# A change to a kernel

A Trainium2 kernel in Tile. Each change is traced through the code before it is run; then its result is given, and at the end why.

## The inputs

From the reference program:

~~~python
D_MODEL = 1024
BATCH = 1
SEQ = 2048
DEPTH = 2
CONV_WIDTH = D_MODEL // 2
CONV_HEADS = 8
CONV_K = 3
POOL_WIDTH = D_MODEL // 2
POOL_WINDOWS = (2, 4, 8, 16)
POOL_GROUPS = len(POOL_WINDOWS)
POOL_GROUP_DIM = POOL_WIDTH // POOL_GROUPS
MIX_WIDTH = CONV_WIDTH + POOL_WIDTH
IN_COLS = 4 * CONV_WIDTH + 2 * POOL_WIDTH
NORM_EPS = 1e-6
kernel_name = "hybrid_shortconv_pool_parallel_adaln"
_drawn_inputs = setup_inputs
def setup_inputs(seed: int = 0) -> dict:
    key = jax.random.key(seed)
    ks = jax.random.split(key, 12)
    f32 = jnp.float32
    x = jax.random.normal(ks[0], (BATCH, SEQ, D_MODEL), f32)
    c = jax.random.normal(ks[1], (BATCH, D_MODEL), f32)
    w_ada = jax.random.normal(ks[2], (DEPTH, D_MODEL, 3 * D_MODEL), f32) * D_MODEL ** -0.5
    b_ada = 0.01 * jax.random.normal(ks[3], (DEPTH, 3 * D_MODEL), f32)
    g_pre = 1.0 + 0.02 * jax.random.normal(ks[4], (DEPTH, D_MODEL), f32)
    w_in = jax.random.normal(ks[5], (DEPTH, D_MODEL, IN_COLS), f32) * D_MODEL ** -0.5
    w_conv = jax.random.normal(ks[6], (DEPTH, CONV_K, CONV_WIDTH), f32) * CONV_K ** -0.5
    w_pool = jax.random.normal(ks[7], (DEPTH, POOL_GROUPS, POOL_GROUP_DIM, POOL_GROUP_DIM), f32) * POOL_GROUP_DIM ** -0.5
    pool_scale = 1.0 + 0.1 * jax.random.normal(ks[8], (DEPTH, POOL_WIDTH), f32)
    w_out = jax.random.normal(ks[9], (DEPTH, MIX_WIDTH, D_MODEL), f32) * MIX_WIDTH ** -0.5
    g_post = 1.0 + 0.02 * jax.random.normal(ks[10], (DEPTH, D_MODEL), f32)
    return {"x": x, "c": c, "w_ada": w_ada, "b_ada": b_ada, "g_pre": g_pre, "w_in": w_in,
            "w_conv": w_conv, "w_pool": w_pool, "pool_scale": pool_scale,
            "w_out": w_out, "g_post": g_post}
def setup_inputs(seed=0):
    import zlib
    import numpy as np
    out = dict(_drawn_inputs(seed))
    spreads = {}
    factors = {'b_ada': 2.823, 'g_post': 3.656}
    for name, (base, spread) in spreads.items():
        noise = np.random.default_rng([zlib.crc32(name.encode()), seed]).standard_normal(out[name].shape)
        drawn = base * np.exp(spread * noise) if base else spread * noise
        out[name] = __import__('jax').numpy.asarray(drawn.astype(out[name].dtype))
    for name, factor in factors.items():
        out[name] = (out[name] * factor).astype(out[name].dtype)
    return out
~~~

## The kernel

This version passes the check below. Parts that the changes do not touch are left out, as marked.

~~~python
from contextlib import ExitStack, contextmanager
import concourse.bass as bass
import concourse.tile as tile
from concourse import mybir
from concourse._compat import with_exitstack
F32 = mybir.dt.float32
F32R = mybir.dt.float32r
AF = mybir.ActivationFunctionType
ALU = mybir.AluOpType
P = 128
D = 1024
T = 2048
DEPTH = 2
KT = D // P
KH = KT // 2
HS = 512
# ... lines 17 to 19 left out
NCG = 4
# ... lines 21 to 26 left out
EXTRA = (2, 6)
@with_exitstack
def trunk(ctx: ExitStack, tc: tile.TileContext, xt, c, wada, vec, rcp, win, wupt, wpool, wout, out):
    nc = tc.nc
    const = ctx.enter_context(tc.tile_pool(name="const", bufs=1))
    slots = ctx.enter_context(tc.tile_pool(name="slots", bufs=1))
    held = {}
    @contextmanager
    def working(t, r, n, w, v):
        with ExitStack() as st:
            for name, bufs in (("t", t), ("r", r), ("l", n), ("w", w), ("v", v)):
                if bufs:
                    held[name] = st.enter_context(tc.tile_pool(name=name + str(t), bufs=bufs, reuse_waits="tile"))
# ... lines 40 to 42 left out
    psa = ctx.enter_context(tc.tile_pool(name="psa", bufs=2, space=bass.MemoryType.PSUM))
    def tmp(name, dtype=F32):
        return held["t"].tile([P, HALO + TB], dtype, tag="t", name=name)
    def half(name, dtype=F32):
        return held["r"].tile([P, HS], dtype, tag="r", name=name)
    def landing(name, dtype=F32):
        return held["l"].tile([P, HS], dtype, tag="l", name=name)
    def slot(i, shape, name, dtype=F32R):
        return slots.tile(shape, dtype, tag=f"q{i}", name=name)
# ... lines 52 to 54 left out
        return psa.tile([P, HS], F32, tag="aux", name=name)
# ... lines 56 to 69 left out
        nc.gpsimd.memset(hz[l], 0.0)
        nc.gpsimd.memset(hu[l], 0.0)
    wu = {
        (l, g): dram.tile([P, KT, P], F32, name=f"wu{l}_{g}") for l in range(DEPTH) for g in range(NCG)
    }
    x1 = [dram.tile([P, KT, TB], F32, name=f"x1_{b}") for b in range(NB)]
    yin = {(l, b): dram.tile([P, KT, TB], F32, name=f"yin{l}_{b}") for l in range(DEPTH) for b in range(NB)}
    late = [dram.tile([P, KH, 3, HS], F32, name=f"late{n}") for n in range(DEPTH * NB)]
    sums = {
        (l, n): dram.tile([P, 2, 4, KH * P], F32R, name=f"sums{l}_{n}") for l in range(DEPTH) for n in range(3 * NCG)
    }
    ysp = {
        (l, b): dram.tile([P, KT, TB], F32, name=f"ysp{l}_{b}") for l in range(DEPTH) for b in range(NB)
    }
    epsc = const.tile([P, 1], F32, name="epsc")
    nc.vector.memset(epsc, EPS)
    E2, E1 = 0.7, 1.22
    class Work:
        def __init__(self):
            self.q = []
        def run(self, us):
            while us > 0 and self.q:
                try:
                    c = next(self.q[0])
                except StopIteration:
                    self.q.pop(0)
                    continue
                if c is None:
                    break
                us -= c
            return us
        def drain(self):
# ... lines 102 to 140 stand in the diff
            nc.scalar.copy(hi, src)
        else:
            e_hi.tensor_copy(hi, src)
        e_lo.tensor_tensor(lo, src, hi.bitcast(F32), op=ALU.subtract)
    class Weights:
        def __init__(self, src, places, raw=None):
            self.src, self.places, self.raws, self.ws = src, places, {}, {}
            self.raw = raw or (lambda: held["w"].tile([P, HS], F32, tag="w", name="raw"))
            self.loaded = self.highs = self.settled = 0
        def load(self, upto):
            while self.loaded < min(upto, len(self.src)):
                m = self.loaded
                self.raws[m] = self.raw()
                nc.sync.dma_start(self.raws[m].rearrange("p (a b) -> p a b", b=P), self.src[m])
                self.loaded += 1
        def high(self, upto):
            self.load(upto)
            while self.highs < min(upto, len(self.src)):
                m = self.highs
                self.ws[m] = slot(self.places[m % len(self.places)], [P, 2, KH, P], "ws")
                nc.scalar.copy(self.ws[m][:, 0], self.raws[m].rearrange("p (a b) -> p a b", b=P))
                self.highs += 1
        def settle(self, upto):
            us = 0
            self.high(upto)
            while self.settled < min(upto, len(self.src)):
                m = self.settled
                t, raw = self.ws[m], self.raws.pop(m).rearrange("p (a b) -> p a b", b=P)
                nc.vector.tensor_tensor(t[:, 1], raw, t[:, 0].bitcast(F32), op=ALU.subtract)
                self.settled += 1
                us += E2
            return us
    def load_first(src, dst, raw, defer):
        raw = raw.rearrange("p (a b) -> p a b", b=P)
        nc.sync.dma_start(raw, src)
        parts = [
            lambda n=n: split(raw[:, n * KH : (n + 1) * KH], dst[n][:, 0], dst[n][:, 1], nc.scalar, nc.gpsimd)
# ... lines 178 to 180 left out
        defer.append(parts[1])
# ... lines 182 to 197 left out
    def ada_task(l, j):
        w = []
        def load():
            for n in range(2):
                w.append(landing("adaw"))
# ... lines 203 to 219 left out
    def rsqrt_steps(ps, n, r):
        v = half("rs_v")[:, :n]
        a = half("rs_a")[:, :n]
        nc.scalar.activation(a, ps, AF.Ln, bias=epsc)
        nc.scalar.activation(v, ps, AF.Identity, bias=epsc)
# ... lines 225 to 228 left out
    def rsqrt_short(ps, n, r, between=None):
        for i, _ in enumerate(rsqrt_steps(ps, n, r)):
            if i == 0 and between is not None:
                between()
        return r
    def mean_split(acc):
        ah, al = half("ah", F32R), half("al", F32R)
        split(acc, ah, al, nc.scalar, nc.vector)
        return ah, al
    def mean_mm(parts):
        ps = aux("ps_stat")
        for i in range(2):
            nc.tensor.matmul(ps, lhsT=ones, rhs=parts[i], start=i == 0, stop=i == 1)
        return ps
    def add_square(accs, s, src):
        if s not in accs:
            accs[s] = half("acc")
            nc.scalar.activation(accs[s], src, AF.Square)
            return 0
        q = half("sq")
        nc.scalar.activation(q, src, AF.Square)
        nc.vector.tensor_tensor(accs[s], accs[s], q, op=ALU.add)
        return E2
    def x_src(l, k, o, n):
        if l == 0:
            return xt[k * P : (k + 1) * P, o : o + n]
        return x1[o // TB][:, k, o % TB : o % TB + n]
    def x_pair(l, q, o, n):
        if l == 0:
            return xt[2 * q * P : 2 * (q + 1) * P, o : o + n].rearrange("(k p) t -> p k t", p=P)
        return x1[o // TB][:, 2 * q : 2 * q + 2, o % TB : o % TB + n]
    def out_dst(k, o, n, m=1):
        return out[k * P : (k + m) * P, o : o + n]
    xstat = {}
    ry = {}
    def x_stat_task(b, s, k, accs, later):
        t = []
        def load():
            t.append(landing("xin"))
            nc.sync.dma_start(t[0], x_src(0, k, b * TB + s * HS, HS))
        def steps():
            first = s not in accs
            if first:
                accs[s] = half("acc")
            q = accs[s] if first else half("sq")
            nc.scalar.activation(q, t[0], AF.Square)
            yield None
            if not first:
                nc.vector.tensor_tensor(accs[s], accs[s], q, op=ALU.add)
                yield E2
            if k == KT - 1:
                yield from stat_steps(accs.pop(s), (0, b, s), later)
        return load, steps, E2 * ((k > 0) + (k == KT - 1))
    def stat_steps(acc, key, later):
        ah, al = half("ah", F32R), half("al", F32R)
        nc.scalar.copy(ah, acc)
        yield None
        nc.vector.tensor_tensor(al, acc, ah.bitcast(F32), op=ALU.subtract)
        later(3, lambda: xstat.update({key: mean_mm((ah, al))}))
        yield E2
    def prenorm_hi(hi, l, k, u, r):
        nc.vector.scalar_tensor_tensor(u, u, apre[:, l, k : k + 1], r, op0=ALU.mult, op1=ALU.mult)
        nc.scalar.activation(hi, u, AF.Identity, bias=mod[:, l, k : k + 1])
    def prenorm_lo(hi, lo, l, k, u):
        nc.vector.scalar_tensor_tensor(lo, u, mod[:, l, k : k + 1], hi.bitcast(F32), op0=ALU.add, op1=ALU.subtract)
    PASSES = ((0, 0), (0, 1), (1, 0))
    def mm_k(ws, ps, rhs, k, first, last, passes=PASSES, end=(1, 0)):
        for wi, ri in passes:
            for s in range(len(ps)):
                nc.tensor.matmul(
                    ps[s],
                    lhsT=ws[k // KH][:, wi, k % KH, :],
                    rhs=rhs(k, ri, s),
                    start=first and (wi, ri) == PASSES[0],
                    stop=last and (wi, ri) == end,
                )
    wp = {}
    def load_wpool(l):
        wp[l] = const.tile([P, NCG, P], F32, tag="wp", name="wp")
        nc.sync.dma_start(wp[l], wpool[l])
    def mix_task(l, g, n, later):
        raw = []
        def load():
            raw.append(landing("wupt"))
            nc.sync.dma_start(raw[0].rearrange("p (a b) -> p a b", b=P), wupt[l, g][:, n * KH : (n + 1) * KH])
        def steps():
            ps = aux("ps_wu")
            for k in range(KH):
                o = slice(k * P, (k + 1) * P)
                nc.tensor.matmul(ps[:, o], lhsT=raw[0][:, o], rhs=wp[l][:, g, :], start=True, stop=True)
            def keep():
                t = half("wk")
                nc.scalar.copy(t, ps)
                nc.gpsimd.dma_start(wu[l, g][:, n * KH : (n + 1) * KH], t.rearrange("p (a b) -> p a b", b=P))
            later(1, keep)
            yield 0.3
        return load, steps, 0.3
    PAIRS = [(kind, i) for i in range(NCG) for kind in ("P", "A", "B")]
    COL = {"ua": UA, "ba": BA, "ca": CA, "ga": GA, "up": UP, "gp": GP}
    PAIR_OF = {"A": ("ua", "ca"), "P": ("up", "gp"), "B": ("ba", "ga")}
# ... lines 329 to 342 stand in the diff
        def steps():
            r0, r1 = [t.bitcast(F32) for t in rs]
            x, xh = pair(half("s13", F32R)), pair(half("s13h", F32R))
            xf = x.bitcast(F32)
            tt = nc.vector.tensor_tensor
            a21, a11, a22, a12 = r0[:, 0], r0[:, 1], r1[:, 0], r1[:, 1]
            tt(xf[:, 0], a21, a22, op=ALU.add)
            tt(xf[:, 1], a11, a21, op=ALU.subtract)
            tt(r0[:, 1], xf[:, 0], a11, op=ALU.subtract)
            tt(r1[:, 1], a12, r0[:, 1], op=ALU.subtract)
            yield 4 * 0.4
            yield None
            nc.scalar.copy(xh, xf)
            for t in rs:
                nc.scalar.copy(t[:, 0], t.bitcast(F32)[:, 1])
            yield None
            tt(x, xf, xh.bitcast(F32), op=ALU.subtract)
            for t in rs:
                tt(t[:, 1], t.bitcast(F32)[:, 1], t.bitcast(F32)[:, 0], op=ALU.subtract)
            dst = sums[l, n]
            nc.gpsimd.dma_start(dst[:, 0, 0:4:2, cols].bitcast(F32), xh.bitcast(F32))
            nc.gpsimd.dma_start(dst[:, 1, 0:4:2, cols].bitcast(F32), xf)
            for m in range(2):
                nc.gpsimd.dma_start(dst[:, :, 1 + 2 * m, cols].bitcast(F32), rs[m].bitcast(F32))
            yield E2 + 0.8
        return load, steps, E2 + 2.4
    START_ORDER = [("ua", 0), ("ua", 1)] + [(kind, i) for i in range(2) for kind in ("ca", "ba", "ga")]
    START_ORDER += [(kind, i) for i in range(2) for kind in ("up", "gp")]
    START_ORDER += [(kind, i) for i in range(2, NCG) for kind in ("ua", "up", "ca", "gp", "ba", "ga")]
    IN_ORDER = [(kind, i) for i in range(NCG) for kind in ("ua", "up", "ca", "gp", "ba", "ga")]
    def windows(l, b, g, u):
        nc.vector.tensor_copy(hu[l][:, g, :], u[:, TB : TB + HALO])
        cur, w = u, 1
        while w < WINDOWS[g]:
            nxt = tmp("win")
# ... lines 378 to 382 left out
        if b == 0:
            e = half("edge")[:, :HALO]
# ... lines 385 to 400 left out
    class Later:
        def __init__(self):
            self.now, self.q = 0, []
        def __call__(self, n, f):
            self.q.append((self.now + n, f))
# ... lines 406 to 411 left out
        def flush(self):
            while self.q:
                self.tick()
    def in_phase(l, b, hrhs, tasks, later, started, yplaces, wplaces):
# ... lines 416 to 418 left out
        def put_y(k, t, o, n):
            for h in halves(o, n):
                d = y[k][h // HS] = slot(yplaces[k][h // HS], [P, 2, HS], "y")
                nc.scalar.copy(d[:, 0], t[:, h - o : h - o + HS])
# ... lines 423 to 427 left out
        def use_up(g, o, n, pss):
            u = tmp("u")
            nc.vector.tensor_copy(u[:, :HALO], hu[l][:, g, :])
            for h, ps in zip(halves(o, n), pss):
                nc.scalar.copy(u[:, HALO + h : HALO + h + HS], ps)
            yield 0.2
            us[g] = yield from windows(l, b, g, u)
        def use_gp(g, o, n, pss):
            m = us[g]
            sg = tmp("sgp")[:, :TB]
# ... lines 438 to 443 left out
        def use_ua(i, o, n, pss):
            if o == 0:
                usb[i] = tmp("ua")
            for h, ps in zip(halves(o, n), pss):
                nc.scalar.copy(usb[i][:, h : h + HS], ps)
            yield None
        def use_ca(i, o, n, pss):
            if o == 0:
                zt[i] = tmp("z")
                ct[i] = tmp("cv")
# ... lines 454 to 466 left out
        def use_ga(i, o, n, pss):
            t = ct[i][:, o : o + n]
            sg = tmp("sga")[:, :n]
# ... lines 470 to 476 left out
        order = START_ORDER
        pss, wss, other_half = started
        first = len(wss)
        work = Work()
        mixes = [mix_task(l, 0, n, later) for n in range(2)]
        for load, _, _ in mixes:
            load()
        ws = Weights([w_src(l, *order[n], h) for n in range(first, len(order)) for h in range(2)], wplaces)
        uses = [use[order[n][0]](order[n][1], 0, HS, [pss[n]]) for n in range(first)]
        for _ in range(5):
            next(other_half)
        next(uses[0])
        next(uses[1])
        next(uses[2])
        for _ in other_half:
            pass
        for steps in uses:
            for _ in steps:
                pass
        for part in (range(0, 3), range(3, first)):
            ps1 = {n: bank("ps_in") for n in part} if part[0] == 0 else {}
            for n, k in [(n, k) for k in range(KT) for n in part] if ps1 else [(n, k) for n in part for k in range(KT)]:
                if n not in ps1:
                    ps1[n] = bank("ps_in")
                    work.run(5)
                if n == 4 and k == 0:
                    for _, steps, _ in mixes:
                        for _ in steps():
                            pass
                mm_k(wss[n], [ps1[n]], lambda k, ri, s_: hrhs(k, ri, 1), k, k == 0, k == KT - 1)
                if part[0]:
                    later.tick()
                    work.run(0.6)
                if k == KT - 1:
                    kind, i = order[n]
                    work.q.append(use[kind](i, HS, HS, [ps1[n]]))
                if n == 4 and k == KT - 1:
                    ws.load(2)
                if n == 5 and k == KT - 1:
                    ws.high(1)
                    ws.load(3)
                if n == 6:
                    if k == 3:
                        ws.settle(1)
# ... lines 521 to 527 stand in the diff
            m = 2 * (n - first)
            for k in range(KT):
                mm_k([ws.ws[m], ws.ws[m + 1]], ps, hrhs, k, k == 0, k == KT - 1)
                later.tick()
                free = 1.25
                hh = m + k // KH
                if k % KH == 0:
                    ws.high(hh + 3)
                    ws.load(hh + 5)
                if k % KH == 1:
                    free -= ws.settle(hh + 3)
                free = work.run(free)
                if free > 0:
                    bg.run(free + 1)
            work.q.append(use[kind](i, 0, TB, ps))
        work.drain()
        bg.drain()
        later.flush()
        return lambda k: y[k]
    PRODUCTS = (
        ("A11", "B11"), ("S2", "T2"), ("S3", "T3"), ("S1", "T1"), ("A12", "B21"), ("A22", "T4"), ("S4", "B22"),
    )
    EARLY = ("B11", "T2", "T3", "T1")
# ... lines 551 to 557 stand in the diff
        ct = {}
        nm = 7 * len(PAIRS)
        pos = {"load": 0, "high": 0, "settle": 0}
        def load(upto):
            while pos["load"] < min(upto, nm):
                m = pos["load"]
                n, (a, _) = m // 7, PRODUCTS[m % 7]
                kind, i = PAIRS[n]
                if a in SUM:
                    ops[m] = slot(ring[m % len(ring)], [P, 2, KH, P], "ws")
                    nc.gpsimd.dma_start(ops[m].rearrange("p a b c -> p a (b c)"), sums[l, n][:, :, SUM[a]])
                else:
                    row, part = QUARTER[a]
                    raws[m] = held["w"].tile([P, HS], F32, tag="w", name="raw")
                    nc.sync.dma_start(
                        raws[m].rearrange("p (a b) -> p a b", b=P), w_src(l, PAIR_OF[kind][row], i, part)
                    )
                pos["load"] += 1
        def high(upto):
            load(upto)
            while pos["high"] < min(upto, nm):
                m = pos["high"]
                if m in raws:
                    ops[m] = slot(ring[m % len(ring)], [P, 2, KH, P], "ws")
                    nc.scalar.copy(ops[m][:, 0], raws[m].rearrange("p (a b) -> p a b", b=P))
                pos["high"] += 1
        def settle(upto):
            us = 0
            high(upto)
            while pos["settle"] < min(upto, nm):
                m = pos["settle"]
                if m in raws:
                    raw = raws.pop(m).rearrange("p (a b) -> p a b", b=P)
                    nc.vector.tensor_tensor(ops[m][:, 1], raw, ops[m][:, 0].bitcast(F32), op=ALU.subtract)
# ... lines 592 to 595 left out
            if k == NCG - 1:
                kept[k] = t
            else:
                nc.gpsimd.dma_start(yin[l, b][:, k], t)
        lo = slice(0, HS)
        hi = slice(HS, TB)
        mult, add = ALU.mult, ALU.add
        tt = nc.vector.tensor_tensor
        def after_a(i, z, second, v, d):
            tt(second[:, hi], v, second[:, hi], op=mult)
            nc.vector.tensor_copy(hz[l][:, i, :], z[:, TB : TB + 2])
            ct[i] = tmp("cv")[:, :TB]
            yield E2 + 0.1
            yield from conv(l, i, ct[i], z, 0, TB)
        def after_b(i, t, second, v):
            tt(t[:, hi], v, t[:, hi], op=mult)
            yield E2
            tt(t, t, second, op=mult)
            put_y(i, t)
            yield E1
        def after_p(i, u, second):
            pd = yield from windows(l, b, i, u)
            pool_gate(l, i, pd, second)
            put_y(NCG + i, pd)
            yield E1
        mix = Work()
        load(LOAD)
        high(HIGH)
        settle(SETTLE)
        for f in fills[:4]:
            f[0]()
        for f in fills[:4]:
# ... lines 628 to 634 stand in the diff
                z = tmp("z")
                nc.vector.tensor_copy(z[:, :2], hz[l][:, i, :])
                second = z[:, 2 : 2 + TB]
            else:
                second = tmp("second")[:, :TB]
            if kind == "P":
                u = tmp("u")
                nc.vector.tensor_copy(u[:, :HALO], hu[l][:, i, :])
            a = c = d = v = None
            for p, (_, hn) in enumerate(PRODUCTS):
                m = 7 * n + p
                load(m + 1 + LOAD)
                ps = bank("ps_in") if p < 4 else (a, c, d)[p - 4]
                for k in range(KH):
                    for wi, ri in PASSES:
                        nc.tensor.matmul(
                            ps, lhsT=ops[m][:, wi, k, :], rhs=h[hn][k][:, ri, :],
                            start=p < 4 and k == 0 and (wi, ri) == (0, 0), stop=k == KH - 1 and (wi, ri) == (1, 0),
                            skip_group_check=p > 3,
                        )
                later.tick()
                free = 2.5
                if n == 0:
                    if p in (0, 1):
                        for f in fills[4 + 4 * p : 8 + 4 * p]:
                            f[1]()
                            free -= E2
                        for f in fills[8 + 4 * p : 12 + 4 * p]:
# ... lines 663 to 669 stand in the diff
                high(m + 1 + HIGH)
                if p == 0:
                    a = ps
                    v = held["v"].tile([P, HS], F32, tag="v", name="v")
                    nc.scalar.copy(v, a)
                elif p == 1:
                    tt(v, ps, v, op=add)
                    free -= E2
                elif p == 2:
                    c = ps
                    tt(second[:, hi], c, v, op=add)
                    free -= E2
                elif p == 3:
                    d = ps
                    tt(second[:, hi], d, second[:, hi], op=add)
                    free -= E2
                elif p == 4 and kind == "P":
                    nc.scalar.copy(u[:, HALO : HALO + HS], a)
                elif p == 5:
                    tt(second[:, lo], c, v, op=add)
                    free -= E2
                    if kind == "A":
                        tt(second[:, lo], a, second[:, lo], op=mult)
                        free -= E2
                    else:
                        nc.scalar.activation(second, second, AF.Silu)
                    if kind == "B":
                        mix.drain()
                        t = ct[i]
                        tt(t[:, lo], a, t[:, lo], op=mult)
                        free -= E2
                elif p == 6:
                    if kind == "P":
                        tt(u[:, HALO + HS :], d, v, op=add)
                        mix.q.append(after_p(i, u, second))
                    else:
                        tt(v, d, v, op=add)
                        mix.q.append(after_a(i, z, second, v, d) if kind == "A" else after_b(i, t, second, v))
                    free -= E2
                free = mix.run(free)
                if (n or p > 3) and n < len(PAIRS) - 1:
                    bg.run(max(free, 0.1))
                if n == len(PAIRS) - 2 and p == 6:
                    bg.drain()
        mix.drain()
        later.flush()
# ... lines 716 to 719 left out
    def y_fills(l, b, yplaces):
        y = [[None] * NH for _ in range(KT)]
        raws = {}
        def load(k, s):
            raws[k, s] = landing("yraw")
            nc.sync.dma_start(raws[k, s], yin[l, b][:, k, s * HS : (s + 1) * HS])
        def settle(k, s, kept):
            t = y[k][s] = slot(yplaces[k][s], [P, 2, HS], "y")
            src = kept[k][:, s * HS : (s + 1) * HS] if k in kept else raws.pop((k, s))
            split(src, t[:, 0], t[:, 1], nc.scalar, nc.vector)
        return y, load, settle
    def out_phase(l, b, y, nl, nb, ws, hplaces, lplaces):
        log_exp()
        h = {name: [None] * KH for name in EARLY + LATE}
# ... lines 734 to 736 left out
        accs = {}
        def place(k, name, it):
            h[name][k] = slot(next(it), [P, 2, HS], "h")
            return h[name][k]
        def settle(t, raw):
            split(raw, t[:, 0], t[:, 1], nc.scalar, nc.vector)
        def operands(k):
            xs = []
            def load():
                for kk in (k, k + KH):
                    xs.append(tmp("xin")[:, :TB])
                    nc.sync.dma_start(xs[-1], x_src(nl, kk, nb * TB, TB))
            def steps():
                a, c = xs
                sh = lambda kk: mod[:, nl, kk : kk + 1]
                for t, kk in ((c, k + KH), (a, k)):
# ... lines 753 to 755 left out
                r1, r3, r2 = [half(n) for n in ("r1", "r3", "r2")]
                nc.scalar.activation(c, c, AF.Identity, bias=sh(k + KH))
# ... lines 758 to 761 left out
                nc.scalar.copy(t1[:, 0], r1)
# ... lines 763 to 767 left out
                nc.scalar.copy(t2[:, 0], r2)
                nc.scalar.copy(t3[:, 0], r3)
# ... lines 770 to 780 left out
                for t, raw in ((t2, r2), (t3, r3)):
                    tt(t[:, 1], raw, t[:, 0].bitcast(F32), op=ALU.subtract)
                    yield E2
            return load, steps, 0
        def evict(j, ps):
            for s in range(NH):
                t = half("yg")
                nc.scalar.activation(t, ps[s], AF.Copy, scale=gg[:, l, j : j + 1])
                nc.gpsimd.dma_start(ysp[l, b][:, j, s * HS : (s + 1) * HS], t)
                first = s not in accs
                if first:
                    accs[s] = half("acc")
                q = accs[s] if first else half("sq")
                nc.scalar.activation(q, ps[s], AF.Square)
                yield None
                if not first:
                    tt(accs[s], accs[s], q, op=ALU.add)
                    yield E2
        def norm():
            for s in range(NH):
                yield from rsqrt_steps(xstat.pop((nl, nb, s)), HS, rn[:, s * HS : (s + 1) * HS])
        rn = tmp("rn")[:, :TB]
        work = Work()
        work.q.append(norm())
        ops = [operands(k) for k in range(KH)]
        ops[0][0]()
        nl_ = 0
        for j in range(KT):
            ps = [bank("ps_out") for _ in range(NH)]
            for n, k in enumerate(range(KT) if j else OUT_ORDER):
                hh = 2 * j + n // KH
                mm_k([ws.ws[2 * j], ws.ws[2 * j + 1]], ps, lambda k, ri, s: y[k][s][:, ri], k, n == 0, n == KT - 1)
                free = 1.25
                if n % KH == 0:
                    ws.high(hh + 3)
                    ws.load(hh + 5)
                if n % KH == 1:
                    free -= ws.settle(hh + 3)
                if n == 6 and j < KH:
                    work.q.append(ops[j][1]())
                    if j + 1 < KH:
                        ops[j + 1][0]()
                work.run(free)
# ... lines 824 to 827 left out
        def fill(n, name, k, it=iter(lplaces)):
            p = next(it)
            def load():
                spare[name, k] = landing("late")
                nc.sync.dma_start(spare[name, k], spill[:, k, n])
            def fin():
                t = h[name][k] = slot(p, [P, 2, HS], "h")
                settle(t, spare.pop((name, k)))
            return load, fin
        fills = [fill(n, name, k) for n, name in enumerate(LATE) for k in range(KH)]
        st = {}
        def opening(p):
# ... lines 840 to 842 left out
            if p == 1:
                st["parts"] = [mean_split(accs.pop(s)) for s in range(NH)]
            if p == 3:
                st["mean"] = [mean_mm(parts) for parts in st["parts"]]
                for s in range(NH):
                    ry[l, b, s] = rsqrt_short(st["mean"][s], HS, half("ry"))
        return h, fills, opening
    def finish_tasks(l, b, later):
        accs = {}
        def task(s, k):
            e = []
            def load():
                e.extend([landing("fin"), landing("fin")])
                nc.sync.dma_start(e[0], ysp[l, b][:, k, s * HS : (s + 1) * HS])
                nc.sync.dma_start(e[1], x_src(l, k, b * TB + s * HS, HS))
            def steps():
# ... lines 859 to 866 left out
                first = s not in accs
                if first:
                    accs[s] = half("xacc")
                q = accs[s] if first else e[0]
# ... lines 871 to 873 left out
                if not first:
                    nc.vector.tensor_tensor(accs[s], accs[s], q, op=ALU.add)
                    yield E2
                if k == KT - 1:
                    yield from stat_steps(accs.pop(s), (l + 1, b, s), later)
            return load, steps, E2 * (2 + (l + 1 < DEPTH) * ((k > 0) + (k == KT - 1)))
        return [task(s, k) for s in range(NH) for k in range(KT)]
    def out_last(l, b, y, ws, spare):
# ... lines 882 to 891 left out
        wide = lambda name, n: tmp(name)[:, :D].rearrange("p (a b) -> p a b", b=n)
        xs0 = []
        for part, (po, n) in enumerate(((0, HS), (HS, HS // 2), (HS + HS // 2, HS // 2))):
            o = n0 + po
            if part == 0:
                yg = [wide("yg", n) for _ in range(4)]
            else:
                yg = [half("yg").rearrange("p (a b) -> p a b", b=n) for _ in range(4)]
            acc = half("yacc")[:, :n]
            xs = []
            pst = aux("ps_stat")[:, :n]
            for j in range(KT):
# ... lines 904 to 907 left out
                for i, k in enumerate(OUT_ORDER if part or j == 0 else range(KT)):
                    if part == 0 and i % KH == 1:
                        ws.settle(2 * j + i // KH + 3)
# ... lines 911 to 914 left out
                    if part == 2 and j == KT - 1 and i == 5:
                        nc.tensor.matmul(pst, lhsT=onesf, rhs=acc, start=True, stop=False)
                if j == 0 and pending:
                    pending.pop()()
                if part == 0 and j == 3:
                    for q in range(4):
                        xs.append(slot(spare[q], [P, 2, n], "xl", F32) if q < 3 else wide("xl", n))
                        nc.sync.dma_start(xs[q], x_pair(l, q, o, n))
                if part == 2 and j == KT - 1:
                    sq = half("sq")[:, :n]
                    nc.scalar.activation(sq, ps, AF.Square)
                    nc.tensor.matmul(pst, lhsT=onesf, rhs=sq, start=False, stop=True)
                elif j == 0:
                    nc.scalar.activation(acc, ps, AF.Square)
                else:
                    sq = half("sq")[:, :n]
                    nc.scalar.activation(sq, ps, AF.Square)
                    nc.vector.tensor_tensor(acc, acc, sq, op=ALU.add)
# ... lines 933 to 936 left out
                if part and j == 3:
                    for q in range(2):
                        t = slot(spare[(2 * (part - 1) + q) % 3], [P, KH, n], "xl", F32)
                        nc.sync.dma_start(t, x1[b][:, 4 * q : 4 * q + 4, po : po + n])
                        xs += [t[:, :2], t[:, 2:]]
            def fin(yg=yg, xs=xs, pst=pst, part=part, acc=acc, n=n, o=o):
                if part < 2:
                    nc.tensor.matmul(pst, lhsT=onesf, rhs=acc, start=True, stop=True)
                r = rsqrt_short(pst, n, half("ry")[:, :n])
                finish(yg, n, o, xs, r)
            pending.append(fin)
        pending.pop()()
    def start(l):
# ... lines 950 to 953 left out
        ct = tmp("c")[:1, :D]
# ... lines 955 to 958 left out
        def load_xs(s, i):
            for q in (2 * i, 2 * i + 1):
                xs[s].append(slot(16 + 2 * s + 8 * i + q % 2, [P, 2, HS], f"x{s}{q}", F32))
# ... lines 962 to 966 left out
        def squares(s, i):
            q = sqs[s]
            e = nc.gpsimd if s else nc.vector
            for k in range(4 * i, 4 * i + 4):
                q.append(half("sq"))
# ... lines 972 to 998 left out
        def load_group(n):
            kind, i = START_ORDER[n]
            wt_ = lambda: tmp("w3", F32R)[:, :D].rearrange("p (a b c) -> p a b c", b=KH, c=P)
            place = ((32, 33), (34, None), (None, None), (20, 21), (28, 29), (22, 23), (30, 31))[n]
            dst = [wt_() if q is None else slot(q, [P, 2, KH, P], "w4") for q in place]
            raw = slot((18, 19, 26, 27)[n - 2], [P, D], "raw", F32) if 2 <= n < 6 else tmp("raw")[:, :D]
            return load_first(win[l, COL[kind] + i], dst, raw, defer)
# ... lines 1006 to 1011 left out
        wt = tmp("wt")[:, :HS]
# ... lines 1013 to 1034 left out
        r = tmp("rn")[:, :HS]
# ... lines 1036 to 1038 left out
        pss.append(aux("ps_in7"))
# ... lines 1040 to 1043 left out
        for n in range(KT):
# ... lines 1045 to 1050 left out
            for g in ((1,), (2, 3), (4, 5), (6,), (), (), (), ())[n]:
                wss.append(load_group(g))
            for _ in range((1, 1, 1, 2, 2, 0, 0, 0)[n]):
                defer.pop(0)()
# ... lines 1055 to 1071 left out
            h0_mm(range(len(wss)), n, his)
            if n == KT - 2:
                parts = half("ah", F32R), half("al", F32R)
                split(sqs[1][3], *parts, nc.scalar, nc.gpsimd)
                st = mean_mm(parts)
        h_lo(0, KT - 1)
        h0_mm(range(len(wss)), KT - 1, los)
        r = tmp("rn")[:, :HS]
        rsqrt_short(st, HS, r)
        def other_half():
            for k in range(KT):
                h_hi(1, k, r)
                if k > 0:
                    h_lo(1, k - 1)
                yield
            h_lo(1, KT - 1)
        return hrhs, (pss, wss, other_half())
    blocks = [(l, b) for l in range(DEPTH) for b in range(NB)]
    PLACED = [(k, n) for k in OUT_ORDER for n in range(NH)]
    E = mybir.EngineType
    yplaces = [[16 + 2 * k, 17 + 2 * k] for k in range(KT)]
    yorder = [p for two in yplaces for p in two]
    wplaces = [32, 33, 34]
    hplaces = list(range(16))
    units = [(n, u) for n in range(3 * NCG) for u in range(2)]
    mine = lambda kinds: [(n, u) for n, u in units if PAIRS[n][0] in kinds]
    def out_weights(l, places, raw=None):
        return Weights([wout[l, j][:, n * KH : (n + 1) * KH] for j in range(KT) for n in range(2)], places, raw)
    with working(9, 4, 4, 3, 0):
        with tc.manual_schedule(engines={E.DVE, E.PE, E.Activation}):
            hrhs, started = start(0)
        with tc.manual_schedule():
            later = Later()
# ... lines 1105 to 1113 stand in the diff
            y0 = in_phase(0, 0, hrhs, tasks, later, started, yplaces, wplaces)
            y = [y0(k) for k in range(KT)]
    with working(5, 8, 6, 3, 2), tc.manual_schedule():
        ws = out_weights(0, wplaces)
        ws.load(3)
        ws.settle(2)
        for n, (l, b) in enumerate(blocks[1:], 1):
            lplaces = yorder[4:]
            h, fills, opening = out_phase(*blocks[n - 1], y, l, b, ws, hplaces, lplaces)
            ring = wplaces[:2] + yorder[:4] + wplaces[2:3]
            hp = {}
            it = iter(hplaces)
            for k in range(KH):
                for name in ("B11", "T1", "T3", "T2"):
                    hp[name, k] = next(it)
            it = iter(lplaces)
            for name in LATE:
                for k in range(KH):
                    hp[name, k] = next(it)
            later = Later()
            tasks = finish_tasks(*blocks[n - 1], later)
            rest = mine("P") + mine("AB")[2 * EXTRA[0] :]
            if (l, b) == (0, 1):
# ... lines 1137 to 1145 stand in the diff
            old = ring
            after = [old[(nu + m) % len(old)] for m in range(len(old))]
            places = [hp[name, k] for name in EARLY for k in range(KH)]
            late_places = [hp[name, k] for name in LATE for k in range(KH)]
            d = dict(zip(PLACED, places))
            yplaces = [[d[k, m] for m in range(NH)] for k in range(KT)]
            y, y_load, y_settle = y_fills(l, b, yplaces)
            last = n + 1 == len(blocks)
            if last:
                ws = out_weights(l, after + late_places[:9], lambda: landing("raw"))
            else:
                ws = out_weights(l, after[:3])
            inner = [(k, m) for k, m in PLACED if k != NCG - 1]
            def close(p):
                def f(kept):
                    if p == 0:
                        for q in inner[:4]:
                            y_load(*q)
                        ws.load(1)
                        return 0
                    for q in inner[4 * p - 4 : 4 * p]:
                        y_settle(*q, kept)
                    for q in inner[4 * p : 4 * p + 4]:
                        y_load(*q)
                    return 2.8 + (ws.settle(p - 2) if p > 2 else 0)
                return f
            closing = {p: close(p) for p in range(5)}
            kept = in_seven(l, b, h, fills, opening, tasks, later, old, closing)
            for m in range(NH):
                y_settle(NCG - 1, m, kept)
            yorder = [p for two in yplaces for p in two]
            wplaces = after[:3]
            hplaces = late_places + after[3:]
            if last:
                out_last(l, b, y, ws, late_places[9:])
def kernel(**inputs):
# ... lines 1182 to 1210 left out
    args = [nc.dram_tensor(k, v.shape, F32, kind="ExternalInput").ap() for k, v in arrays.items()]
    args.append(nc.dram_tensor("yt", (D, T), F32, kind="ExternalOutput").ap())
# ... lines 1213 to 1216 left out
~~~

## The check

Each version is built for the chip and then run in the instruction-level simulator with its race detector on. The run must end, and the outputs must be finite and agree with the reference within bounds. A version can fail by a data race, a semaphore race, a deadlock, NaN or inf, wrong values, a read of memory that it has not written, or a refusal by the build. The simulator fills memory that was never written with NaN and refuses most reads of bytes that still belong to an earlier tile. Tile gives a tile its slot at its first write; tiles of one tag take their slots in the order in which the code first writes them, while other ready work may be reordered; a deadlock over slots is found when the kernel is built. The race detector takes semaphore waits and drains, with what follows from them, as order. Queue order serves between TensorE's matmuls and transposes, except in the row-tile case below; on another engine it does not order a compute instruction's write after an earlier compute instruction's read, whatever the distance. It also counts as data races, when nothing orders them, two engines on one PSUM bank and 32-partition quadrant, reads included; two matmuls from different row tiles of one tiling mode into one bank and quadrant; and two Pool instructions in which different Q7 cores both read or both write the same 16 partitions, the cores being counted from each operand's start partition. A wait on an engine's compute instruction covers its earlier compute instructions. Most reads of SBUF or PSUM bytes last written under another tensor's name are refused, padding included.

## Change 1, to the kernel above

~~~diff
--- before.py
+++ after.py
@@ -102,39 +102,44 @@
             while self.q:
                 self.run(1e9)
     class Paced:
-        def __init__(self, tasks, lead, turns):
-            self.tasks, self.lead, self.turns = list(tasks), lead, turns
+        def __init__(self, tasks, lead, turns, abreast=2):
+            self.tasks, self.lead, self.turns, self.abreast = list(tasks), lead, turns, abreast
             self.left = sum(t[2] for t in self.tasks)
-            self.loaded = self.at = 0
-            self.gen = None
+            self.loaded = self.begun = 0
+            self.active = []
             self.credit = 0.0
-        def prime(self, at):
-            while self.loaded < min(len(self.tasks), at + self.lead + 1):
+        def prime(self, upto):
+            while self.loaded < min(len(self.tasks), upto):
                 self.tasks[self.loaded][0]()
                 self.loaded += 1
         def run(self, free=1e9):
-            self.credit = min(self.credit + self.left / max(1, self.turns), 4.0)
+            self.credit = min(self.credit + self.left / max(1, self.turns), 5.0)
             self.turns -= 1
             if self.turns <= 0:
-                self.credit = 1e9
-            while self.at < len(self.tasks) and self.credit > 0 and free > 0:
-                if self.gen is None:
-                    self.prime(self.at)
-                    self.gen = self.tasks[self.at][1]()
+                self.credit = free = 1e9
+            n = 0
+            while self.credit > 0 and free > 0:
+                if n == len(self.active):
+                    if n == self.abreast or self.begun == len(self.tasks):
+                        break
+                    self.prime(self.begun + 1)
+                    self.active.append(self.tasks[self.begun][1]())
+                    self.begun += 1
+                    self.prime(self.begun + self.lead)
                 try:
-                    c = next(self.gen)
+                    c = next(self.active[n])
                 except StopIteration:
-                    self.gen = None
-                    self.at += 1
+                    self.active.pop(n)
                     continue
                 if c is None:
-                    break
+                    n += 1
+                    continue
                 self.credit -= c
                 self.left -= c
                 free -= c
         def drain(self):
             self.turns = 0
-            while self.at < len(self.tasks):
+            while self.active or self.begun < len(self.tasks):
                 self.run()
     def split(src, hi, lo, e_hi, e_lo):
         if e_hi is nc.scalar:
@@ -329,14 +334,16 @@
     def w_src(l, kind, i, half=None):
         w = wu[l, i] if kind == "up" else win[l, COL[kind] + i]
         return w if half is None else w[:, half * KH : (half + 1) * KH]
-    def sum_task(l, n, u):
+    def sum_task(l, n, u, wide):
         kind, i = PAIRS[n]
         rs = []
         cols = slice(u * 2 * P, (u + 1) * 2 * P)
         pair = lambda t: t.rearrange("p (a b) -> p a b", b=2 * P)
         def load():
+            if wide:
+                both = tmp("raw01", F32R)
             for h in (0, 1):
-                rs.append(pair(landing(f"raw{h}", F32R)))
+                rs.append(pair(both[:, h * HS : (h + 1) * HS] if wide else landing(f"raw{h}", F32R)))
                 for row in (1, 0):
                     src = w_src(l, PAIR_OF[kind][row], i)[:, h * KH + 2 * u : h * KH + 2 * u + 2]
                     nc.sync.dma_start(rs[h][:, 1 - row].bitcast(F32).rearrange("p (a b) -> p a b", b=P), src)
@@ -521,7 +528,7 @@
                         ws.high(2)
                     if k == KT - 1:
                         ws.settle(2)
-        bg = Paced(tasks, 1, 7 * (len(order) - first) - 4)
+        bg = Paced(tasks, 1, 8 * (len(order) - first) - 6)
         for n in range(first, len(order)):
             kind, i = order[n]
             ps = [bank("ps_in") for _ in range(NH)]
@@ -551,7 +558,7 @@
     LATE = ("B21", "T4", "B22")
     QUARTER = {"A11": (0, 0), "A12": (0, 1), "A22": (1, 1)}
     SUM = {"S1": 0, "S2": 1, "S3": 2, "S4": 3}
-    LOAD, HIGH, SETTLE = 6, 2, 1
+    LOAD, HIGH, SETTLE = 6, 3, 2
     def in_seven(l, b, h, fills, opening, tasks, later, ring, closing):
         ops, raws = {}, {}
         kept = {}
@@ -628,7 +635,7 @@
             f[1]()
         for f in fills[4:8]:
             f[0]()
-        bg = Paced(tasks, 2, nm - 4 - 9)
+        bg = Paced(tasks, 1, nm - 4 - 11)
         for n, (kind, i) in enumerate(PAIRS):
             final = n == len(PAIRS) - 1
             if kind == "A":
@@ -663,7 +670,7 @@
                             f[0]()
                     opening(p)
                     if p == 2:
-                        bg.prime(0)
+                        bg.prime(1)
                 if final and p in closing:
                     free -= closing[p](kept)
                 free -= settle(m + 1 + SETTLE)
@@ -1105,9 +1112,9 @@
             tasks = [mix_task(0, g, n, later) for g in range(1, NCG) for n in range(2)]
             tasks += [ada_task(0, 2 * KT + k) for k in range(KT)]
             tasks += [call_task(lambda: ada_fin(0, 2, 0, KT), 0.3)]
-            tasks += [sum_task(0, n, u) for n, u in units]
+            tasks += [sum_task(0, n, u, True) for n, u in units]
             tasks += [call_task(lambda: load_wpool(1), 0.1)]
-            tasks += [sum_task(1, n, u) for n, u in mine("AB")[: 2 * EXTRA[0]]]
+            tasks += [sum_task(1, n, u, True) for n, u in mine("AB")[: 2 * EXTRA[0]]]
             tasks += [mix_task(1, g, n, later) for g in range(NCG) for n in range(2)]
             accs = {}
             tasks += [x_stat_task(1, s, k, accs, later) for s in range(NH) for k in range(KT)]
@@ -1137,9 +1144,9 @@
                 tasks += [ada_task(1, j) for j in list(range(8, 16)) + list(range(8))]
                 tasks += [call_task(lambda: (ada_fin(1, 1, 0, KT), ada_fin(1, 0, 0, KT)), 0.5)]
                 rest = sorted(rest)
-                tasks += [sum_task(1, n_, u) for n_, u in rest[: 2 * EXTRA[1]]]
+                tasks += [sum_task(1, n_, u, False) for n_, u in rest[: 2 * EXTRA[1]]]
             if (l, b) == (1, 0):
-                tasks = [sum_task(1, n_, u) for n_, u in sorted(rest)[2 * EXTRA[1] :]] + tasks
+                tasks = [sum_task(1, n_, u, False) for n_, u in sorted(rest)[2 * EXTRA[1] :]] + tasks
                 tasks += [ada_task(1, 2 * KT + k) for k in range(KT)]
                 tasks += [call_task(lambda: ada_fin(1, 2, 0, KT), 0.3)]
             nu = 7 * len(PAIRS)
~~~

### Trace

1. The diff in order, no judgement yet.
- `Paced`: one generator becomes a list `active` of at most `abreast=2`. `prime(upto)` calls loads, the credit cap goes from 4 to 5, and `None` moves to the next task instead of ending the call.
- `sum_task`: a `wide` flag. True puts both raw halves in one `tmp("raw01")` (tag "t"); False keeps two `landing` tiles (tag "l").
- `in_phase`: turns become `8 * (len(order) - first) - 6`.
- `in_seven`: HIGH 2 to 3, SETTLE 1 to 2 (tags `q{ring}`, "w"); lead 2 to 1; turns `nm - 4 - 11`; `prime(0)` becomes `prime(1)`.
- Call sites: True in the first phase, where pools are t=9, r=4, l=4, w=3; False in the second, where they are t=5, r=8, l=6, w=3, v=2.

2. `run` by hand. First call: n=0 and `active` is empty, so `prime(1)` loads task 0, its generator is appended, begun=1, and `prime(2)` loads task 1. A middle call with two tasks at `None`: n goes 0, 1, 2, and `n == self.abreast` breaks. At the end `begun == len(self.tasks)` breaks. `drain` sets turns 0, the call makes `credit = free = 1e9`, and every call moves each active generator at least one step, so the loop ends. A task's load always precedes its generator.

3. Can a second task overtake the first where order matters? In `x_stat_task` the `accs` dictionary is shared. k=6 pauses at `None` after its Square, and k=7 pauses at the same point. The next call starts at n=0, so k=6 adds before k=7 adds and pops. Generators of one shape never pass each other. For k=0, `accs[s]` is set and written before its `None`, so k=1 sees it. `mix_task(1, ...)` needs `wp[1]`; `load_wpool(1)` begins four sum tasks earlier.

4. `call_task(lambda: ada_fin(...))` can begin while the last `ada_task` is paused at a `None`. Whether `ada_task` yields one stands in lines left out. That remains unproved either way.

5. `wide` shapes: `tmp` is HALO+TB columns wide, and x tiles sliced to TB are cut into `s * HS` halves with HS=512, so `h * HS : (h + 1) * HS` for h=0, 1 stays inside. `pair` views 512 as 2 x 256. The rows (1, 0) DMA into `rs[h][:, 0]` and `[:, 1]`, so all 1024 columns are written under this name before `tt(xf[:, 0], a21, a22, ...)`. Operands are SBUF, partitions start at 0, and no engine changes. PSUM is not touched.

6. Do three raw01 tiles (two active, one lead) overfill t=9? With a steady group such as i=2, visible `tmp` uses are ua, u with rolling win, z, cv, sgp, sga. ua plus the pool result plus z, cv and one gate tile make about 5, and 5+3=8. Hidden lines may add one. The sums start after mix and ada tasks, past the opening's raw and w3 tiles. It fits as far as printed, with little room.

7. Tag "r" has 4 slots. A sum task takes x, then xh one `None` later. Two tasks both past their copies would hold 4, and a fifth, `half("edge")` from `windows` at b=0, would then need task A's final subtraction, later in code: a possible cycle if both are on the Vector engine. Does the pacing reach that? Credit near 0.85 a turn: A starts and pays 1.6; the next positive call brings A to `None` and B pays 1.6; then A copies xh and B reaches `None`; then A finishes (1.5) and only afterwards B copies xh and C starts. Live tiles are A.x, A.xh, B.x, later B.x, B.xh, C.x: three, and edge is the fourth. Four would need spare credit over 1.6 and `free` over 1.6 in the call that starts B, followed at once by an edge. It is possible, not shown.

8. x_stat at the s boundary: ah and al of s=0 wait for `later(3, ...)`, with acc for s=1, sq of k=1 and sq of k=2: five for 4 slots. The Square of k=2 waits. Can it be freed? `mean_mm` is on TensorE three ticks on, and its weights are settled up to `hh+3`, about 12 turns ahead. TensorE goes on without the stalled ScalarE unless a bank turnover falls between, so ah and al are released. This is a stall rather than a visible cycle. In `drain`, the add of sq stands next on VectorE and frees its slot.

9. Tag "l". First phase: an ada task lands 2 tiles; if two could be active plus one lead, 6 exceed 4. The SP queue would wait for task A's readers, which need no newer DMA, while weights run ahead (`ws.load(hh + 5)`). Second phase: 3 tasks x 2 = 6 = l for sums and finish tasks. The late fills are consumed around n=0, with `bg.prime(1)` holding 2 at p=2. `closing` starts on the final pair, after `bg.drain()`.

10. HIGH 3, SETTLE 2: the ring has 7 slots. At product m, `high(m + 4)` handles up to op m+3, whose slot held m-4, multiplied earlier. `load(m + 7)` fills op m+6, whose slot held m-1, also multiplied before. Raws left after `settle(m + 3)` lie in m+3..m+6: at most A12, A22 and the next A11, 3 of w=3. In the prologue only m=0 is raw among 0..2. Each low part is still written after its high copy.

11. Second-phase "r" with 8: two ry, then four for two sums or two xacc plus ah and al, 6 in all; one edge makes 7.

12. Turn counts: `in_seven` calls bg 3+70=73 times against 69 turns, so late calls run unbounded and `drain` finishes. Tiles are tracked through their views, so no missing wait appears: reordering tasks changes only traced order. Sums DRAM tiles are written in phases before the one that reads them, except the last eight `sum_task(1, ...)` units, which are background tasks of the `(1, 0)` block that reads them.

13. Weighing: no certain fault is found. The riskiest new access is `half("s13")`/`half("s13h")` for two sum tasks on four slots; the stagger given by `self.credit -= c` keeps three live in the typical run. The likeliest failure would be a slot deadlock found by the build, next an early `ada_fin`. A pass is forecast.

Verdict before the run: it passes the check (chance of passing: 66 in 100).

### Result

The version deadlocked.

~~~text
DeadlockException: Deadlock detected!
Tile ps_wu_2767 (needed by I-2768, InstMatmult from kernel.py::323) is waiting for a slot of tag 'aux' of pool 'psa' (bufs=2); all of that tag's slots are held by ps_wu_2753, ps_wu_2760.
Tile wupt_2786 (needed by I-2787, InstDMACopy from kernel.py::318) is waiting for a slot of tag 'l' of pool 'l9' (bufs=4); all of that tag's slots are held by wupt_2758, wupt_2765, wupt_2772, wupt_2779.
If the tiles on a line above must be live at the same time, raise bufs= for their tag or give some of them another tag.
  line 1220, in kernel: with tile.TileContext(nc) as tc:
~~~

## Trying a fix

TensorE waits for an `aux` slot for ps_wu_2767, both slots being held by ps_wu_2753 and ps_wu_2760; the load of wupt_2786 waits behind four unread wupt tiles. The ids run at a pitch of 7, one load and DMA plus one PSUM tile and four matmuls, so no `keep` was issued between these mixes. Seven wupt tiles in a row fit only the eight `mix_task(1, g, n, later)`. `keep` is left to `later`, which no tick serves inside one `run`. The changed line `self.credit = free = 1e9` lets one call take all the mixes and go on to the first `x_stat_task`. Its Square waits for an `xin` load behind wupt_2786 and stands before the `keep` copies on ScalarE: a cycle. One repair is to issue each copy before a third mix, in `drain` too, in `mix_task` itself.

~~~diff
--- before.py
+++ after.py
@@ -322,9 +322,15 @@
                 o = slice(k * P, (k + 1) * P)
                 nc.tensor.matmul(ps[:, o], lhsT=raw[0][:, o], rhs=wp[l][:, g, :], start=True, stop=True)
+            done = []
             def keep():
+                if done:
+                    return
+                done.append(True)
                 t = half("wk")
                 nc.scalar.copy(t, ps)
                 nc.gpsimd.dma_start(wu[l, g][:, n * KH : (n + 1) * KH], t.rearrange("p (a b) -> p a b", b=P))
             later(1, keep)
+            yield None
+            keep()
             yield 0.3
         return load, steps, 0.3
~~~

At most two mixes can be paused, and each issues its copy at the next tick or on resuming, so a third `ps_wu` never precedes the first two copies, nor does a later Square in an unbounded call. The `done` list keeps the copy single. The first two background mixes still make both halves of `wu[0, 1]` in one call. What remains is the four-slot tag `r`: two sum tasks with an edge, or the Square at the `s` boundary, may form a second cycle. Chance of passing: 66 in 100.

The patched version deadlocked.

~~~text
DeadlockException: Deadlock detected!
Tile al_2882 (needed by I-2888, InstTensorTensor from kernel.py::291) is waiting for a slot of tag 'r' of pool 'r9' (bufs=4); all of that tag's slots are held by acc_2837, acc_2878, ah_2881, sq_2886.
Tile xin_2904 (needed by I-2905, InstDMACopy from kernel.py::273) is waiting for a slot of tag 'l' of pool 'l9' (bufs=4); all of that tag's slots are held by xin_2884, xin_2890, xin_2894, xin_2900.
If the tiles on a line above must be live at the same time, raise bufs= for their tag or give some of them another tag.
  line 1226, in kernel: with tile.TileContext(nc) as tc:
~~~

### A second try, on top of the first

The first fault is gone: no `aux` or wupt line is left, and another fault that it hid shows at the `s` boundary of `x_stat_task`. al_2882, first written by I-2888, waits for a slot of tag `r`. Two of the four, acc_2837 and ah_2881, are freed by the users of al; acc_2878 belongs to the next half; sq_2886 is freed by an add that stands behind I-2888 on VectorE. The xin_2904 line is the load queue behind it. The `yield None` between `ah` and `al` in `stat_steps`, combined with the changed `n += 1` and `continue`, lets the next half's Square take the last slot before `al`. One repair is to write `al` before another task resumes. Without that yield, both accs, ah and al fill exactly four slots.

~~~diff
--- before.py
+++ after.py
@@ -288,5 +288,4 @@
         ah, al = half("ah", F32R), half("al", F32R)
         nc.scalar.copy(ah, acc)
-        yield None
         nc.vector.tensor_tensor(al, acc, ah.bitcast(F32), op=ALU.subtract)
         later(3, lambda: xstat.update({key: mean_mm((ah, al))}))
~~~

With `ah` and `al` written back to back, `al` takes the fourth slot and its subtraction frees the finished acc. Later squares wait for `mean_mm` on TensorE or for the preceding add on VectorE, and neither stands behind them here. The ids show no `mm_k` matmuls between the halves, so this is `bg.drain()`, where no weight split intervenes. Remaining risks are the eight-slot `r` pool and the six-slot `l` pool of the second phase, with late fills and finish tasks that no run has reached yet. Chance of passing: 66 in 100.

The patched version passed the check.

The runs confirm both cures: the patched version passed the check (it was not run on a chip). `abreast=2` stays. A call now starts at most two mixes beyond those it finishes, and nothing runs between `ah` and `al`. Try 1 blames the changed `self.credit = free = 1e9`, but the second message's ids put the stretch in `drain`, whose `run()` had `free=1e9` before. Its "nor does a later Square" is too strong: the Square of an `x_stat_task` begun beside a paused mix comes before that mix's copy. That is harmless, because only one copy is then pending and the load that the Square needs is not behind a third `ps_wu`. `later(3, ...)` still leaves `mean_mm` to the flush.

## Why change 1 failed

A pool slot comes free only when its readers have run, and under `tc.manual_schedule`, as here, a reader placed later in the code helps only if nothing ahead of it on its engine waits, directly or through others, for that slot. A task that pops with its evacuation left to `later` is not bounded by `abreast`, so its unread tiles can pile up ahead of such a reader. Before the change nothing in the code guaranteed a tick between mixes; the other pacing likely spread them out.

The second rule: where the first write of a tile stands ahead of the instructions that free its tag's slots, another tile must not take the last slot before it, unless some slot can come free without that write. The earlier `run` ended the call at a `None` and resumed the same task, so no Square of another task could come between `ah` and `al`.

On a chip. The build stops while the instructions are being ordered, so no program exists and nothing reaches a chip.

The trace in hindsight. No step visited `later(1, keep)` in `mix_task`. Step 2 ran only tasks that stop at `None`, and steps 6 and 9 took `abreast=2` plus the lead as the bound on what is live. A mix task yields 0.3 and ends, and `self.active.pop(n)` followed by another append shows that several can pass in one call.

Step 12 saw calls run unbounded but did not ask what waits for a tick meanwhile; `bg.drain()` stands before `later.flush()`. Step 9 counted the "l" slots of the first phase for ada tasks only.

Step 8 counted the sq tiles with ah and al of s=0 both written. It missed the order in which the last Square of s=0 and the first of s=1 stop at `None` together: a Square of s=1 then comes between ah and al and takes the slot that al needs. Its last sentence is false for that order: the subtraction that writes al, not the add of sq, stands next on VectorE. Its view that a wait for `mean_mm` on TensorE is a stall holds for the drain of the patched version, where that tag still has four slots and `mean_mm` is still left to `later`.

Steps 7 and 13 suspected s13 slots and an early `ada_fin`; those lines stay unchanged in the patched version, which passed.

To carry over. When a change lets a task runner begin more tasks per call, or can shift tasks into a drain, check for each task what it leaves to a deferred callback. Count the PSUM tiles left unread until the next tick against the tag's bufs, also in a drain that precedes the flush. Then look at each pause inside a task: another task may now take the slot that its next write needs.
